# A change to a kernel

A Trainium2 kernel in raw Bass. Each change is traced through the code before it is run; then its result is given, and at the end why.

## The inputs

From the reference program:

~~~python
D_MODEL = 1024
BATCH = 1
SEQ = 512
DEPTH = 2
SSM_WIDTH = D_MODEL // 4
MLSTM_WIDTH = D_MODEL // 4
NSA_WIDTH = D_MODEL // 2
D_MIX = SSM_WIDTH + MLSTM_WIDTH + NSA_WIDTH
SSM_GROUP = 16
SSM_GROUPS = SSM_WIDTH // SSM_GROUP
SSM_STATE = 64
DT_MIN = 1e-3
DT_MAX = 1e-1
MLSTM_HEADS = 4
MLSTM_HEAD_DIM = MLSTM_WIDTH // MLSTM_HEADS
MLSTM_CHUNK = 128
MLSTM_CONV = 4
NSA_HEAD_DIM = 64
NSA_HEADS = NSA_WIDTH // NSA_HEAD_DIM
NSA_KV_GROUPS = 2
NSA_KV_WIDTH = NSA_KV_GROUPS * NSA_HEAD_DIM
CMP_BLOCK = 32
CMP_STRIDE = 16
CMP_HIDDEN = 256
SEL_BLOCK = 64
SEL_TOPN = 8
WINDOW = 256
Q_BLOCK = 128
FORCE_SCORE = 1e4
NEG_INF = -1e30
ROPE_THETA = 500000.0
ROPE_DIMS = NSA_HEAD_DIM // 4
D_FF = 4 * D_MODEL
EPS = 1e-6
D_IN = SSM_WIDTH + 4 * MLSTM_WIDTH + 2 * MLSTM_HEADS + NSA_WIDTH + 6 * NSA_KV_WIDTH + 3 * NSA_HEADS
kernel_name = 'hybrid_s5_mlstm_nsa_sandwich'
F32 = jnp.float32
~~~

The reference program's inputs, by name, type and shape:

~~~text
x: float32 [1, 512, 1024]
positions: int32 [1, 512]
ln_mix_pre: float32 [2, 1024]
ln_mix_post: float32 [2, 1024]
ln_mlp_pre: float32 [2, 1024]
ln_mlp_post: float32 [2, 1024]
w_in: float32 [2, 1024, 2592]
w_out: float32 [2, 1024, 1024]
ssm_lambda_re: float32 [2, 16, 64]
ssm_lambda_im: float32 [2, 16, 64]
ssm_b_re: float32 [2, 16, 64, 16]
ssm_b_im: float32 [2, 16, 64, 16]
ssm_c_re: float32 [2, 16, 16, 64]
ssm_c_im: float32 [2, 16, 16, 64]
ssm_d: float32 [2, 256]
ssm_log_dt: float32 [2, 16]
ssm_w_glu: float32 [2, 256, 256]
mlstm_conv: float32 [2, 4, 512]
mlstm_b_i: float32 [2, 4]
mlstm_b_f: float32 [2, 4]
cmp_pe_k: float32 [2, 32, 64]
cmp_w1_k: float32 [2, 2048, 256]
cmp_w2_k: float32 [2, 256, 64]
cmp_pe_v: float32 [2, 32, 64]
cmp_w1_v: float32 [2, 2048, 256]
cmp_w2_v: float32 [2, 256, 64]
gn_ssm: float32 [2, 256]
gn_mlstm: float32 [2, 256]
gn_nsa: float32 [2, 512]
mlp_w1: float32 [2, 1024, 4096]
mlp_w2: float32 [2, 4096, 1024]
~~~

## The kernel

This version passes the check below. Parts that the changes do not touch are left out, as marked.

~~~python
from contextlib import ExitStack
import concourse.bass as bass
from concourse import mybir
F32 = mybir.dt.float32
F32R = mybir.dt.float32r
I32 = mybir.dt.int32
ALU = mybir.AluOpType
ACT = mybir.ActivationFunctionType
AX = mybir.AxisListType.X
P = 128
DEPTH, D, T = 2, 1024, 512
NT = T // P
KD = D // P
SSM, MLS, NSA = D // 4, D // 4, D // 2
NG, GH, NP_ = 16, 16, 64
NJ = NG * NP_ // P
L = P
MH, HD, KCONV = 4, 64, 4
NH, NGR = NSA // HD, 2
R = NH // NGR
CB, CS_, CHID = 32, 16, 256
NCMP = T // CS_ - CB // CS_ + 1
WIN = 256
FF = 4 * D
EPS = 1e-6
NEG = -2.0 ** 99
THETA, ROT = 500000.0, HD // 8
D_IN = SSM + 4 * MLS + 2 * MH + NSA + 6 * NGR * HD + 3 * NH
ZF = SSM + 2 * MLS
ZT = D_IN - ZF
ZV, ZO, ZI, ZFG, ZQ = 0, MLS, 2 * MLS, 2 * MLS + MH, 2 * MLS + 2 * MH
ZKC = ZQ + NSA
GW = NGR * HD
ZVC, ZKS, ZVS, ZKW, ZVW = (ZKC + n * GW for n in range(1, 6))
ZG = ZKC + 6 * GW
R_PRE, R_MLP, R_GN, R_D, R_CONV = 0, 8, 16, 24, 26
R_PEK, R_PEV = R_CONV + 4 * KCONV, R_CONV + 4 * KCONV + CB // 2
R_LR = R_PEV + CB // 2
R_LI = R_LR + NJ
R_DT = 96
NROW = R_DT + NJ
TWO_PI = 6.283185307179586
# ... lines 43 to 45 left out
ROUND = 1.5 * 2.0 ** 23
ROUND13 = 1.5 * 2.0 ** 10
PI_IN = 3.1415925
NRAW, NSPLIT = 6, 4
(S_DT, S_X, S_MAG, S_TH, S_R, S_ABS, S_SIN, S_COS, S_ARE, S_AIM, S_DEN, S_RDEN, S_E, S_GRE, S_GIM, S_RHI, S_RLO,
 S_IRE, S_IIM, S_T0, S_T1, S_T2, S_T3) = range(23)
N_PARAMS = 23
COMPRESSED, SELECTED, WINDOW = range(3)
def key_tiles(i):
    return ([(SELECTED, n) for n in range(i + 1)] + [(WINDOW, n) for n in range(max(0, i - WIN // P), i + 1)]
            + [(COMPRESSED, 0)])
def reduce_angle(dve, link, out, angle, whole):
    link(dve.tensor_scalar(whole, angle, 1.0 / TWO_PI, ROUND, ALU.mult, ALU.add))
    link(dve.tensor_scalar(whole, whole, ROUND, None, ALU.subtract))
    for c in (C1, C2, C3):
        link(dve.scalar_tensor_tensor(out, whole, -c, angle, ALU.mult, ALU.add))
        angle = out
    link(dve.tensor_scalar(out, out, PI_IN, -PI_IN, ALU.min, ALU.max))
def absolute(dve, out, x):
    return dve.scalar_tensor_tensor(out, x, -1.0, x, ALU.mult, ALU.max)
def low(dve, g, fl, fh, sq_t, s):
    dve.wait_ge(s["f_hi"], g + 1)
    dve.tensor_tensor(fl[:, g % 16], sq_t[:, g % 2], fh[:, g % 16].bitcast(F32), ALU.subtract).then_inc(s["f_lo"], 1)
def weight_units(t, layer):
    units = []
    cols = [(0, 512), (512, ZF)] + [(ZF + a, min(ZF + a + 512, D_IN)) for a in range(0, ZT, 512)]
# ... lines 72 to 91 left out
def build(nc, t, out):
    ctx = ExitStack()
    with ctx:
        at = [nc.sbuf_base]
        place = {}
        def over(name, shape, under, dt=F32):
            return nc.alloc_sbuf_tensor_at(name, shape, dt, offset=place[under])
        def sb(name, shape, dt=F32):
            place[name] = at[0]
            size = 4
            for n in shape[1:]:
                size *= n
            size = (size + 31) // 32 * 32
            tensor = nc.alloc_sbuf_tensor_at(name, shape, dt, offset=at[0])
            at[0] += size
            return tensor
# ... lines 108 to 110 left out
        xl = sb("xl", [P, KD, T], F32R)
# ... lines 112 to 152 left out
        su = sb("su", [P, 2, T])
        qkr = sb("qkr", [P, 4, KCONV - 1 + T])
        ytok = over("ytok", [P, NT, MLS + NSA], "fbuf")
        work = at[0]
        vr = sb("vr", [P, NJ, T])
        vi = over("vi", [P, NJ, T], "fbuf")
        ctab = sb("ctab", [P, NJ, L + 1])
        stab = sb("stab", [P, NJ, L + 1])
# ... lines 161 to 169 left out
        assert at[0] <= work + NJ * T * 4
        tred = over("tred", [P, NJ, L + 1], "fbuf")
        at[0] = work
        qk = sb("qk", [P, 4, T])
        wT = sb("wT", [P, MH, T])
        kw = sb("kw", [P, NT, MH, HD])
        va = sb("va", [P, NT, MH, HD + 1])
        nu = sb("nu", [P, NT, MH, HD + 1])
        so = sb("so", [P, NT, MLS])
        rows = over("rows", [MH, 8, T], "xl")
        msr = sb("msr", [MH, NT])
        colt = sb("colt", [P, 4, NT, MH])
        cst = sb("cst", [P, 2, HD + 1])
        dec = sb("dec", [P, 2, NT])
        mden = sb("mden", [P, 2, NT, MH])
        mtmp = sb("mtmp", [P, MH, HD + 1])
        mls_end = at[0]
        at[0] = work
        qa = over("qa", [P, NT, R, NGR, HD], "xh")
        flat = over("flat", [P, 2, CB // 2, NGR, NCMP], "xl")
        qh = sb("qh", [P, R, T], F32R)
        ql = sb("ql", [P, R, T], F32R)
        ksh = sb("ksh", [P, 2, T], F32R)
        ksl = sb("ksl", [P, 2, T], F32R)
        kch = sb("kch", [P, P], F32R)
        kcl = sb("kcl", [P, P], F32R)
        vsw = sb("vsw", [P, 2, NT, NGR, HD + 1])
        vca = sb("vca", [P, NGR, HD + 1])
        rtmp = sb("rtmp", [P, 4, NT * NH * ROT])
        hg = sb("hg", [P, 4, NGR * NCMP])
        gate = sb("gate", [P, NT, 3 * NH])
        am = sb("am", [P, 2, 12])
        cf = sb("cf", [P, 2, 12])
        diag = over("diag", [P, 2, 3, R, P], "xl", F32R)
        pT = over("pT", [P, 4, R, P], "xh")
        prod = sb("prod", [P, 2, R, 3, HD])
        masked = sb("masked", [P, T])
        gsq = over("gsq", [P, NT, MLS + NSA], "qh")
        gst = over("gst", [P, 3, NT, 12], "mtmp")
        nsa_end = at[0]
        at[0] = shared
        fh = sb("fh", [P, FF // 2 // P, T], F32R)
        fl = sb("fl", [P, FF // 2 // P, T], F32R)
        act_t = sb("act_t", [P, 2, T])
        sq_t = sb("sq_t", [P, 2, T])
        mlp_end = at[0]
        ps = [ctx.enter_context(nc.psum_tensor(f"ps{n}", [P, 512], F32)) for n in range(8)]
        def sems(text):
            made = {name: ctx.enter_context(nc.semaphore(name)) for name in text.split()}
            numbers = [x.num for x in made.values()]
            assert numbers == list(range(numbers[0], numbers[0] + len(numbers)))
            return made, range(numbers[0], numbers[0] + len(numbers))
        once, _ = sems("x_landed pool_made rope_ready rope_trig setup_steps stored")
        s, layer_sems = sems("""
# ... lines 224 to 229 left out
            m_pad m_conv m_qk m_gateT m_fx m_ln m_rows m_exp m_colT m_bc m_cols m_arg m_w m_s m_p m_kT m_kw
            m_va n_va m_chunk m_state m_nu m_so m_out
            n_rope n_qa n_qT n_q n_ql n_kT n_kh n_k n_flat n_hid n_kcT n_kch n_kc n_gate
            n_score n_max n_diag n_shifted n_exp n_av n_o n_y
            g_sq g_ms g_rt g_y""")
        raw_landed = [s[f"raw_landed{n}"] for n in range(NRAW)]
        def chain(engine, semaphore):
            count = [0]
            def link(instruction):
                count[0] += 1
                instruction.then_inc(semaphore, 1)
                engine.wait_ge(semaphore, count[0])
            return link
        wmaskT_f = over("wmaskT_f", [P, 3, P], "z")
        cmaskT_f = over("cmaskT_f", [P, NT, P], "su")
        with nc.Block() as block:
            @block.sync
            def _(sp):
                sp.dma_start(h[:], t["x"][0].rearrange("(i p) d -> p i d", p=P)).then_inc(once["x_landed"], 16)
                sp.dma_start(posi[:], t["positions"][0].rearrange("(i p) -> p i", p=P),
                             allow_slow_non_contiguous=True).then_inc(once["x_landed"], 16)
                sp.wait_ge(once["x_landed"], 32)
            @block.gpsimd
            def _(pool):
                link = chain(pool, once["pool_made"])
                def keep_where(tile, pattern, base, mult, fill, op=ALU.is_ge):
                    link(pool.affine_select(out=tile, in_=tile, pattern=pattern, base=base,
                                            channel_multiplier=mult, compare_op=op, fill=fill))
                for tile, value in ((ident, 0.0), (mask, 0.0), (wmask, 0.0), (cmask, 0.0), (cvalid, 1.0), (nident, 0.0),
                                    (maskT, 0.0), (bones, 1.0 / GH), (sel, 0.0), (sel2, 0.0), (keep, 1.0),
                                    (prow, 0.0), (wmaskT_f, 0.0), (cmaskT_f, 0.0)):
                    link(pool.memset(tile[:], value))
                link(pool.memset(consts[:, 0:1], TWO_PI / 4))
                link(pool.memset(consts[:, 1:2], EPS))
                for n in range(ROT):
                    link(pool.memset(small[:, 0, n:n + 1], THETA ** (-2.0 * n / (2 * ROT))))
                keep_where(ident[:], [[-1, P]], 0, 1, 1.0, ALU.not_equal)
                keep_where(mask[:, 384:512], [[-1, P]], 0, 1, NEG)
                keep_where(wmask[:, 256:384], [[-1, P]], 0, 1, NEG)
                keep_where(wmask[:, 0:128], [[1, P]], -1, -1, NEG)
                keep_where(cmask[:], [[P, NT], [-CS_, 32]], 1 - CB, 1, NEG)
                keep_where(cvalid[:], [[0, 1]], 1 - CB, 1, 0.0)
                keep_where(nident[:], [[-1, P]], 0, 1, -1.0, ALU.not_equal)
                keep_where(wmaskT_f[:, 0], [[-1, P]], -1, 1, NEG)
                keep_where(wmaskT_f[:, 2], [[1, P]], 0, -1, NEG)
                keep_where(cmaskT_f[:], [[P, NT], [1, P]], 1 - CB, -CS_, NEG)
                keep_where(cmaskT_f[:], [[0, NT], [0, P]], NCMP - 1, -1, NEG)
                keep_where(maskT[:], [[1, P]], 0, -1, NEG)
                keep_where(bones[:].rearrange("p (b c) -> p b c", c=GH), [[-GH, P // GH], [0, GH]], 0, 1, 0.0)
                keep_where(bones[:].rearrange("p (b c) -> p b c", c=GH), [[GH, P // GH], [0, GH]], GH - 1, -1, 0.0)
                keep_where(sel[:], [[-1, MH], [0, P]], 0, 1, 1.0, ALU.not_equal)
                keep_where(sel2[:].rearrange("k a (b c) -> k a b c", b=2), [[-2, 2], [-1, 2], [0, HD]], 0, 1, 1.0,
                           ALU.not_equal)
                keep_where(keep[:].rearrange("k (a b) -> k a b", b=L), [[0, NT], [1, L]], 0, 0, 0.0, ALU.not_equal)
                link(pool.iota(stepi[:], [[1, L + 1]], base=0, channel_multiplier=0))
            N_POOL = 14 + 2 + ROT + 17 + 1
            @block.vector
            def _(dve):
                link = chain(dve, once["setup_steps"])
                dve.wait_ge(once["pool_made"], N_POOL)
                link(dve.tensor_copy(steps[:], stepi[:]))
                for parity in range(2):
                    link(dve.tensor_reduce(par[:, parity:parity + 1], bones[:, GH * parity:P:2 * GH], AX, ALU.add))
                link(dve.tensor_scalar(par[:, 0:2], par[:, 0:2], float(GH), None, ALU.mult))
                link(dve.tensor_scalar(par[:, 2:4], par[:, 0:2], -1.0, None, ALU.mult))
                link(dve.tensor_copy(identr[:], ident[:]))
                link(dve.tensor_scalar(onesr[:], ident[:], 0.0, 1.0, ALU.mult, ALU.add))
                link(dve.tensor_copy(wmaskT[:], wmaskT_f[:]))
                link(dve.tensor_copy(cmaskT[:], cmaskT_f[:]))
                dve.wait_ge(once["x_landed"], 32)
                link(dve.tensor_copy(posf[:], posi[:]))
                link(dve.tensor_tensor(sinr[:], posf[:].unsqueeze(2).to_broadcast([P, NT, ROT]),
                                       small[:, 0:1, :].to_broadcast([P, NT, ROT]), ALU.mult))
                reduce_angle(dve, link, sinr[:], sinr[:], cosr[:])
                absolute(dve, cosr[:], sinr[:]).then_inc(once["rope_ready"], 1)
            @block.scalar
            def _(act):
                act.wait_ge(once["rope_ready"], 1)
                act.activation(cosr[:], cosr[:], ACT.Sin, bias=consts[:, 0:1], scale=-1.0).then_inc(once["rope_trig"], 1)
                act.activation(sinr[:], sinr[:], ACT.Sin).then_inc(once["rope_trig"], 1)
                act.wait_ge(once["rope_trig"], 2)
        with nc.Fori(0, DEPTH) as layer:
            with nc.Block() as block:
                units, widths = weight_units(t, layer)
                splits = [n for n, unit in enumerate(units) if unit[1] == "split"]
                wholes = [n for n, unit in enumerate(units) if unit[1] == "whole"]
                order = {n: k for kind in (splits, wholes) for k, n in enumerate(kind)}
                N_SPLIT = len(splits)
                def unit_tile(n, ring=None):
                    return raw[:, n % NRAW, 0:units[n][2]]
                def landed(engine, n):
                    engine.wait_ge(raw_landed[n % NRAW], 16 * (n // NRAW + 1))
                blocks = []
                first = 0
                for n, width in enumerate(widths):
                    blocks.append((first, KD, n < 2, width))
                    first += KD
                for part in (("out",), ("up", "down"), ("up", "down")):
                    for what in part:
                        for _ in range(4 if what == "up" else 2):
                            deep = FF // 2 // P if what == "down" else KD
                            blocks.append((first, deep, what == "up", 512))
                            first += deep
                assert first == N_SPLIT
                B_IN, B_OUT = 0, 6
                B_UP, B_DOWN = (8, 14), (12, 18)
                N_IN = 6 * KD
                att = [(v, kind, n) for v in range(NT * NGR) for kind, n in key_tiles(v // NGR)]
                att_end = [sum(x[0] <= v for x in att) for v in range(NT * NGR)]
                N_VA = 1 + 2 * NT + 4
                @block.sync
                def _(sp):
                    def load(tile, src, slow=False):
                        params.append(sp.dma_start(tile, src, allow_slow_non_contiguous=slow).then_inc(s["params_landed"], 16))
                    params = []
                    for row, src in (
                        (R_PRE, t["ln_mix_pre"][layer].rearrange("(k p) -> k p", p=P)),
                        (R_MLP, t["ln_mlp_pre"][layer].rearrange("(k p) -> k p", p=P)),
                        (R_GN, t["gn_ssm"][layer].rearrange("(k p) -> k p", p=P)),
                        (R_GN + 2, t["gn_mlstm"][layer].rearrange("(k p) -> k p", p=P)),
                        (R_GN + 4, t["gn_nsa"][layer].rearrange("(k p) -> k p", p=P)),
                        (R_D, t["ssm_d"][layer].rearrange("(k p) -> k p", p=P)),
                        (R_CONV, t["mlstm_conv"][layer].rearrange("k (c p) -> (k c) p", p=P)),
                        (R_PEK, t["cmp_pe_k"][layer].rearrange("(j q) d -> j (q d)", q=2)),
                        (R_PEV, t["cmp_pe_v"][layer].rearrange("(j q) d -> j (q d)", q=2)),
                        (R_LR, t["ssm_lambda_re"][layer].rearrange("(j g) p -> j (g p)", g=2)),
                        (R_LI, t["ssm_lambda_im"][layer].rearrange("(j g) p -> j (g p)", g=2)),
                    ):
                        load(prow[row:row + src.shape[0], :], src)
                    load(dt8[R_DT:R_DT + NJ, :], t["ssm_log_dt"][layer].rearrange("(j g) -> j g", g=2), True)
                    load(bnat[:, 0], t["ssm_b_re"][layer].rearrange("(j g) p h -> (g p) j h", g=2))
                    load(bnat[:, 1], t["ssm_b_im"][layer].rearrange("(j g) p h -> (g p) j h", g=2))
                    load(cnat[:, 0], t["ssm_c_re"][layer].rearrange("(c g) h p -> (g h) c p", c=2))
                    load(cnat[:, 1], t["ssm_c_im"][layer].rearrange("(c g) h p -> (g h) c p", c=2))
                    load(gateb[:, 0:1], t["mlstm_b_i"][layer].unsqueeze(1), True)
                    load(gateb[:, 1:2], t["mlstm_b_f"][layer].unsqueeze(1), True)
                    load(wglu[:], t["ssm_w_glu"][layer].rearrange("(c p) n -> p c n", p=P))
                    load(w2c[:, 0], t["cmp_w2_k"][layer].rearrange("(c p) n -> p c n", p=P))
                    load(w2c[:, 1], t["cmp_w2_v"][layer].rearrange("(c p) n -> p c n", p=P))
                    load(gpost[:, 0], t["ln_mix_post"][layer].partition_broadcast(P))
                    load(gpost[:, 1], t["ln_mlp_post"][layer].partition_broadcast(P))
                    assert len(params) == N_PARAMS
                    for n, (src, kind, width) in enumerate(units):
                        if n >= NRAW:
                            before = n - NRAW
                            sp.wait_ge(s["w_lo" if units[before][1] == "split" else "whole_used"], order[before] + 1)
                        tile = unit_tile(n)
                        if kind == "whole":
                            tile = tile.rearrange("p (j c) -> p j c", j=2)
                        sp.dma_start(tile, src).then_inc(raw_landed[n % NRAW], 16)
                @block.gpsimd
                def _(pool):
                    def split_low(k):
                        pool.wait_ge(s["w_hi"], k + 1)
                        n = splits[k]
                        width = units[n][2]
                        pool.tensor_tensor(wl[:, k % NSPLIT, 0:width], unit_tile(n), wh[:, k % NSPLIT, 0:width].bitcast(F32),
                                           ALU.subtract).then_inc(s["w_lo"], 1)
                    pool.memset(qkr[:, :, 0:KCONV - 1], 0.0).then_inc(s["m_pad"], 1)
                    for k in range(N_IN):
                        split_low(k)
                    pool.wait_ge(s["s5_ypre"], 2)
                    pool.wait_ge(s["evacuated"], 6)
                    pool.memset(va[:], 1.0).then_inc(s["m_va"], 1)
                    pool.wait_ge(s["m_va"], 1)
                    for i in range(NT):
                        pool.tensor_copy(va[:, i, :, 0:HD], z[:, i, ZV:ZV + MLS].rearrange("p (h d) -> p h d", h=MH)).then_inc(
                            s["m_va"], 1)
                    pool_link = chain(pool, s["n_va"])
                    pool.wait_ge(s["n_rope"], 1)
                    pool_link(pool.memset(vsw[:], 1.0))
                    for n, a in enumerate((ZVS, ZVW)):
                        for i in range(NT):
                            pool_link(pool.tensor_copy(vsw[:, n, i, :, 0:HD],
                                                       z[:, i, a:a + GW].rearrange("p (g d) -> p g d", g=NGR)))
                    pool_link(pool.memset(kch[:].bitcast(F32), 0.0))
                    pool_link(pool.memset(kcl[:].bitcast(F32), 0.0))
                    pool_link(pool.memset(vca[:], 0.0))
                    pool_link(pool.memset(vca[0:NCMP, :, HD:HD + 1], 1.0))
                    for v in range(NT * NGR):
                        i, g = v // NGR, v % NGR
                        to = ytok[:, i, MLS + g * R * HD:MLS + (g + 1) * R * HD].rearrange("p (r d) -> p r d", r=R)
                        pool.wait_ge(s["n_o"], v + 1)
                        pool.tensor_tensor(to, prod[:, v % 2, :, 0], prod[:, v % 2, :, 1], ALU.add).then_inc(s["n_y"], 1)
                        pool.wait_ge(s["n_y"], 2 * v + 1)
                        pool.tensor_tensor(to, to, prod[:, v % 2, :, 2], ALU.add).then_inc(s["n_y"], 1)
                    for k in range(N_IN, N_SPLIT):
                        split_low(k)
                @block.scalar
                def _(act):
                    link = chain(act, s["act_steps"])
                    def split_high(k):
                        n = splits[k]
                        width = units[n][2]
                        landed(act, n)
                        if k >= NSPLIT:
                            act.wait_ge(s["w_used"], k - NSPLIT + 1)
                        act.activation(wh[:, k % NSPLIT, 0:width], unit_tile(n), ACT.Copy).then_inc(s["w_hi"], 1)
                    def splits_for(block_numbers, evacuate, hooks=()):
                        start = blocks[block_numbers[0]][0]
# ... lines 430 to 440 left out
                    def product_done(engine, b):
                        engine.wait_ge(s["w_used"], blocks[b][0] + blocks[b][1])
                    def mean_squares(n, src):
                        for i in range(NT):
                            if n or i:
                                act.wait_ge(s["ssq"], NT * n + i)
                            act.activation(junk[:], src[:, i], ACT.Square, accum_out=stat[:, 0, i:i + 1]).then_inc(s["ssq"], 1)
                        act.wait_ge(s["msq"], n + 1)
                        act.activation(stat[:, 2, :], stat[:, 1, :], ACT.Sqrt).then_inc(s["rms"], 1)
                    def turned_high(first, gains, count0):
                        for k in range(KD):
                            act.wait_ge(s["turned"], first + k + 1)
                            act.activation(xh[:, k], ps[k][:], ACT.Identity, scale=pcol[:, gains + k:gains + k + 1]).then_inc(
                                s["x_hi"], 1)
                    def take_in(b):
# ... lines 456 to 458 left out
                        if b == 0:
                            for n in range(2):
                                act.activation(su[:, n], ps[group + n][:], ACT.Copy)
                            for n in range(2):
                                last = act.activation(qkr[:, n, KCONV - 1:], ps[group + 2 + n][:], ACT.Copy)
                        elif b == 1:
                            for n in range(2):
                                last = act.activation(qkr[:, 2 + n, KCONV - 1:], ps[group + n][:], ACT.Copy)
                        else:
                            a = (b - 2) * 512
                            for i in range(NT):
                                last = act.activation(z[:, i, a:a + widths[b]], ps[group + i][:, 0:widths[b]], ACT.Copy)
                        last.then_inc(s["evacuated"], 1)
                    def take_half(b):
                        product_done(act, b)
                        for i in range(NT):
                            last = act.activation(fbuf[:, i, 512 * (b % 2):512 * (b % 2) + 512], ps[4 * (b % 2) + i][:], ACT.Copy)
                        last.then_inc(s["evacuated"], 1)
                    def s5_dt():
                        act.wait_ge(s["cols_ready"], 1)
                        act.activation(small[:, S_DT], pcol[:, R_DT:R_DT + NJ], ACT.Exp).then_inc(s["s5_dt"], 1)
                        act.wait_ge(s["s5_ang"], 1)
                        act.activation(small[:, S_MAG], small[:, S_X], ACT.Exp)
                        act.activation(small[:, S_SIN], small[:, S_R], ACT.Sin)
                        act.activation(small[:, S_COS], small[:, S_ABS], ACT.Sin, bias=consts[:, 0:1], scale=-1.0).then_inc(
                            s["s5_trig"], 1)
                    def s5_tables():
                        act.wait_ge(s["s5_phase"], 2)
                        act.activation(stab[:], tred[:], ACT.Sin).then_inc(s["s5_table"], 1)
                        act.activation(ctab[:], tang[:], ACT.Sin, bias=consts[:, 0:1], scale=-1.0).then_inc(s["s5_table"], 1)
# ... lines 489 to 506 left out
                    link(act.activation(rows[:, 6], rows[:, 6], ACT.Exp, scale=-1.0))
                    act.activation(rows[:, 6], rows[:, 6], ACT.Ln, bias=1.0).then_inc(s["m_ln"], 1)
                    act.wait_ge(s["m_rows"], 1)
                    act.activation(rows[:, 5:8], rows[:, 5:8], ACT.Exp).then_inc(s["m_exp"], 1)
                    for head in range(MH):
                        act.wait_ge(s["m_arg"], head + 1)
                        act.activation(wT[:, head], wT[:, head], ACT.Exp).then_inc(s["m_w"], 1)
                    act.wait_ge(s["n_rope"], 1)
                    act.activation(gate[:], z[:, :, ZG:ZG + 3 * NH], ACT.Sigmoid).then_inc(s["n_gate"], 1)
                    for i in range(NT):
                        act.activation(qa[:, i].rearrange("p r g d -> p g r d"),
                                       z[:, i, ZQ:ZQ + NSA].rearrange("p (g r d) -> p g r d", g=NGR, r=R),
                                       ACT.Copy).then_inc(s["n_qa"], 1)
                    for r in range(R):
                        act.wait_ge(s["n_qT"], r + 1)
                        act.activation(qh[:, r], ps[r][:], ACT.Copy).then_inc(s["n_q"], 1)
                    for n in range(2):
                        act.wait_ge(s["n_kT"], n + 1)
                        act.activation(ksh[:, n], ps[4 + n][:], ACT.Copy).then_inc(s["n_kh"], 1)
                    for n in range(4):
                        act.wait_ge(s["whole_used"], len(wholes) // 2 * (n // 2 + 1))
                        act.activation(hg[:, n], ps[n][:, 0:NGR * NCMP], ACT.Gelu_apprx_tanh).then_inc(s["n_hid"], 1)
                    act.wait_ge(s["n_kcT"], 1)
                    act.wait_ge(s["n_va"], N_VA)
                    act.activation(kch[:, 0:NCMP], ps[4][:, 0:NCMP], ACT.Copy).then_inc(s["n_kch"], 1)
                    for n in range(len(att)):
                        act.wait_ge(s["n_shifted"], n + 1)
                        if n >= 4:
                            act.wait_ge(s["n_av"], n - 3)
                        act.activation(pT[:, n % 4], ps[2 + n % 4][:].rearrange("p (r q) -> p r q", r=R), ACT.Exp,
                                       scale=HD ** -0.5).then_inc(s["n_exp"], 1)
                    for i in range(NT):
                        act.wait_ge(s["n_y"], 2 * NGR * (i + 1))
                        act.wait_ge(s["n_shifted"], len(att))
                        act.activation(gsq[:, i], ytok[:, i], ACT.Square).then_inc(s["g_sq"], 1)
                    act.wait_ge(s["g_ms"], 1)
                    act.activation(gst[:, 1], gst[:, 0], ACT.Sqrt).then_inc(s["g_rt"], 1)
                    for k in range(2):
                        act.activation(xh[:, k], su[:, k], ACT.Copy).then_inc(s["x_hi"], 1)
                    for k in range(2, KD):
                        act.wait_ge(s["turned"], KD + k - 1)
                        act.activation(xh[:, k], ps[k][:], ACT.Identity, scale=pcol[:, R_GN + k:R_GN + k + 1]).then_inc(
                            s["x_hi"], 1)
# ... lines 550 to 556 left out
                        def take(b):
                            product_done(act, b)
                            for n in range(4):
                                f = 4 * (b - B_UP[part]) + n
                                g = 16 * part + f
                                if g >= 2:
                                    act.wait_ge(s["f_sq"], g - 1)
                                act.activation(act_t[:, g % 2], ps[4 * (b % 2) + n][:], ACT.Relu).then_inc(s["f_relu"], 1)
                                if g >= 1 and f >= 1:
                                    high(g - 1)
                            if b == B_UP[part] + 3:
                                high(16 * part + 15)
                        return take
                    def high(g):
                        act.wait_ge(s["f_sq"], g + 1)
                        if g == 16:
                            product_done(act, B_DOWN[0] + 1)
                        act.activation(fh[:, g % 16], sq_t[:, g % 2], ACT.Copy).then_inc(s["f_hi"], 1)
                    def nothing(b):
                        pass
# ... lines 577 to 582 left out
                def _(dve):
                    link = chain(dve, s["dve_steps"])
                    def tt(out_, a, b, op):
                        return dve.tensor_tensor(out_, a, b, op)
                    def root_mean(n):
                        dve.wait_ge(s["ssq"], NT * (n + 1))
                        dve.tensor_scalar(stat[:, 1, :], stat[:, 0, :], 1.0 / D, EPS, ALU.mult, ALU.add).then_inc(s["msq"], 1)
                        dve.wait_ge(s["rms"], n + 1)
                        link(dve.reciprocal(stat[:, 1, :], stat[:, 2, :]))
                    def pre_norm(n):
                        root_mean(n)
                        for i in range(NT):
                            dve.tensor_scalar(fbuf[:, i], h[:, i], stat[:, 1, i:i + 1], None, ALU.mult).then_inc(s["normed"], 1)
                    def turned_low(first, gains):
                        for k in range(KD):
                            dve.wait_ge(s["x_hi"], first + k + 1)
                            dve.scalar_tensor_tensor(xl[:, k], ps[k][:], pcol[:, gains + k:gains + k + 1], xh[:, k].bitcast(F32),
                                                     ALU.mult, ALU.subtract).then_inc(s["x_lo"], 1)
                    def post_norm(n, which):
                        root_mean(n)
                        for i in range(NT):
                            link(dve.scalar_tensor_tensor(fbuf[:, i], fbuf[:, i], stat[:, 1, i:i + 1], gpost[:, which],
                                                          ALU.mult, ALU.mult))
                            tt(h[:, i], h[:, i], fbuf[:, i], ALU.add).then_inc(s["h_new"], 1)
                    def sm_(n):
                        return small[:, n]
# ... lines 609 to 672 left out
                    def by_chunk(ap):
                        return ap.rearrange("p (c l) -> p c l", c=NT)
                    def cos_sin(j):
                        return (ctab[:, j, 0:L].unsqueeze(1).to_broadcast(chunked),
                                stab[:, j, 0:L].unsqueeze(1).to_broadcast(chunked))
# ... lines 678 to 804 left out
                    def rope(x, heads):
                        shape = [P, NT, heads, ROT]
                        size = NT * heads * ROT
                        ts = [rtmp[:, n, 0:size].rearrange("p (i a c) -> p i a c", i=NT, a=heads) for n in range(4)]
                        cos_, sin_ = (v[:].unsqueeze(2).to_broadcast(shape) for v in (cosr, sinr))
                        x1, x2 = x[:, :, :, 0:ROT], x[:, :, :, ROT:2 * ROT]
                        tt(ts[0], x1, cos_, ALU.mult)
                        tt(ts[1], x2, sin_, ALU.mult)
                        tt(ts[2], x2, cos_, ALU.mult)
                        link(tt(ts[3], x1, sin_, ALU.mult))
                        tt(x1, ts[0], ts[1], ALU.subtract)
                        return tt(x2, ts[2], ts[3], ALU.add)
                    link(rope(z[:, :, ZQ:ZQ + NSA].rearrange("p i (a d) -> p i a d", d=HD), NH))
                    for a in (ZKC, ZKS, ZKW):
                        last = rope(z[:, :, a:a + GW].rearrange("p i (a d) -> p i a d", d=HD), NGR)
                        if a != ZKW:
                            link(last)
                    last.then_inc(s["n_rope"], 1)
                    for r in range(R):
                        dve.wait_ge(s["n_q"], r + 1)
                        tt(ql[:, r], ps[r][:], qh[:, r].bitcast(F32), ALU.subtract).then_inc(s["n_ql"], 1)
                    for n in range(2):
                        dve.wait_ge(s["n_kh"], n + 1)
                        tt(ksl[:, n], ps[4 + n][:], ksh[:, n].bitcast(F32), ALU.subtract).then_inc(s["n_k"], 1)
                    for kv, pe_row in ((0, R_PEK), (1, R_PEV)):
                        dve.wait_ge(s["n_kT"], 3 + kv)
                        for g in range(NGR):
                            src = ps[6 + kv][g * HD:(g + 1) * HD, :].rearrange("p (m q) -> p q m", q=CS_)
                            for q in range(2):
                                to = slice(q * HD, (q + 1) * HD)
                                for half in range(2):
                                    js = slice(half * 8, half * 8 + 8)
                                    last = tt(flat[to, kv, js, g, :], src[:, q::2, half:half + NCMP],
                                              pcol[to, pe_row + half * 8:pe_row + half * 8 + 8].unsqueeze(2).to_broadcast(
                                                  [HD, 8, NCMP]), ALU.add)
                        last.then_inc(s["n_flat"], 1)
                    dve.wait_ge(s["n_kch"], 1)
                    tt(kcl[:, 0:NCMP], ps[4][:, 0:NCMP], kch[:, 0:NCMP].bitcast(F32), ALU.subtract)
                    dve.tensor_copy(vca[0:NCMP, :, 0:HD], ps[5][0:NCMP, 0:GW].rearrange(
                        "p (g d) -> p g d", g=NGR)).then_inc(s["n_kc"], 1)
                    dve.wait_ge(s["n_gate"], 1)
                    def maxima(v, r):
                        i, slot = v // NGR, v % 2
                        width = (i + 1) * P
                        n_win = min(i + 1, WIN // P + 1)
                        dve.wait_ge(s["n_score"], R * v + r + 1)
                        for kind, scores_, msk in (
                            (COMPRESSED, ps[1][:, 384:384 + NCMP], cmask[:, i, 0:NCMP]),
                            (WINDOW, ps[1][:, 0:n_win * P], wmask[:, 384 - n_win * P:384]),
                            (SELECTED, ps[0][:, 0:width], mask[:, 512 - width:512]),
                        ):
                            last = dve.tensor_tensor_reduce(masked[:, 0:msk.shape[-1]], scores_, msk, 1.0, 3 * NEG,
                                                            ALU.add, ALU.max, am[:, slot, 3 * r + kind:3 * r + kind + 1])
                            if kind != SELECTED:
                                link(last)
                        last.then_inc(s["n_max"], 1)
                        dve.wait_ge(s["n_max"], R * v + r + 1)
                    def diagonals(v):
                        slot = v % 2
                        if v >= 2:
                            dve.wait_ge(s["n_shifted"], att_end[v - 2])
                        for kind in range(3):
                            shift = am[:, slot].rearrange("p (r k) -> p k r", k=3)[:, kind].unsqueeze(2)
                            last = tt(diag[:, slot, kind], nident[:].unsqueeze(1).to_broadcast([P, R, P]),
                                      shift.to_broadcast([P, R, P]), ALU.mult)
                        last.then_inc(s["n_diag"], 1)
                    def gated(v):
                        i, g, slot = v // NGR, v % NGR, v % 2
                        dve.wait_ge(s["n_av"], att_end[v])
                        if v >= 2:
# ... lines 875 to 888 left out
                        last.then_inc(s["n_o"], 1)
                    for v in range(NT * NGR + 1):
                        if v < NT * NGR:
                            for r in range(R):
                                maxima(v, r)
# ... lines 894 to 907 left out
                    for k in range(2):
                        dve.wait_ge(s["x_hi"], KD + k + 1)
                        tt(xl[:, k], su[:, k], xh[:, k].bitcast(F32), ALU.subtract).then_inc(s["x_lo"], 1)
                    for k in range(2, KD):
                        dve.wait_ge(s["x_hi"], KD + k + 1)
                        dve.scalar_tensor_tensor(xl[:, k], ps[k][:], pcol[:, R_GN + k:R_GN + k + 1], xh[:, k].bitcast(F32),
                                                 ALU.mult, ALU.subtract).then_inc(s["x_lo"], 1)
                    post_norm(1, 0)
                    dve.wait_ge(s["h_new"], NT)
# ... lines 917 to 938 left out
                def _(pe):
# ... lines 940 to 960 left out
                    def turn(src, k0, count, used):
                        for k in range(count):
                            for i in range(NT):
                                last = pe.transpose(ps[k0 + k][:, i * P:(i + 1) * P], src[:, i, k * P:(k + 1) * P], ident[:])
                            last.then_inc(s["turned"], 1)
# ... lines 966 to 1009 left out
                    for m in range(2):
                        pe.wait_ge(s["s5_sq"], m + 1)
                        pe.matmul(ps[4 + m][:], bones[:], tmp[:, m], start=True, stop=True).then_inc(s["s5_ms"], 1)
                    for n, a in enumerate((ZI, ZFG)):
                        for i in range(NT):
# ... lines 1015 to 1025 left out
                    for head in range(MH):
                        pe.matmul(ps[4 + head][:], sel[:, head], rows[:, 4], start=True, stop=True).then_inc(s["m_bc"], 1)
                    pe.wait_ge(s["m_qk"], 4)
                    for n in range(2):
# ... lines 1030 to 1044 left out
                    for c in range(NT):
                        span = slice(c * L, (c + 1) * L)
                        if c:
                            pe.wait_ge(s["m_nu"], c)
                            pe.wait_ge(s["m_state"], 2 * c - 1)
                        for head in range(MH):
                            if c == 0:
                                pe.wait_ge(s["m_p"], head + 1)
                            rows_ = slice(HD * (head % 2), HD * (head % 2) + HD)
                            cols = slice(head * W1, (head + 1) * W1)
                            last = pe.matmul(ps[0][:, cols], wT[:, head, span], va[:, c, head], start=True, stop=True)
                            if c:
                                cols = slice(head // 2 * W1, (head // 2 + 1) * W1)
                                last = pe.matmul(ps[1 + 2 * (head % 2)][:, cols], qk[rows_, head // 2, span],
                                                 cst[rows_, head // 2], start=True, stop=True)
                            if c < NT - 1:
                                a = head // 2
                                last = pe.matmul(ps[2][rows_, a * W1:(a + 1) * W1], kw[:, c, head], va[:, c, head], start=True,
                                                 stop=True)
                        last.then_inc(s["m_chunk"], 1)
                    pe.wait_ge(s["n_rope"], 1)
# ... lines 1066 to 1075 left out
                    for k, n in enumerate(wholes):
# ... lines 1077 to 1081 left out
                        for jj in range(2):
                            for c in range(2):
                                last = pe.matmul(ps[2 * kv + c][:, 0:NGR * NCMP],
                                                 raw[:, n % NRAW, jj * CHID + c * P:jj * CHID + (c + 1) * P],
                                                 flat[:, kv, j0 + jj].rearrange("p g n -> p (g n)"),
                                                 start=j0 + jj == 0, stop=j0 + jj == CB // 2 - 1)
                        last.then_inc(s["whole_used"], 1)
                    pe.wait_ge(s["n_hid"], 4)
                    pe.wait_ge(s["n_k"], 2)
                    for g in range(NGR):
                        blocks_ = slice(g * NCMP, (g + 1) * NCMP)
                        for c in range(2):
                            pe.matmul(ps[4][g * HD:(g + 1) * HD, 0:NCMP], w2c[:, 0, c], hg[:, c, blocks_], start=c == 0, stop=c == 1)
                        for c in range(2):
                            last = pe.matmul(ps[5][0:NCMP, g * HD:(g + 1) * HD], hg[:, 2 + c, blocks_], w2c[:, 1, c],
                                             start=c == 0, stop=c == 1)
                    last.then_inc(s["n_kcT"], 1)
                    pe.wait_ge(s["n_kc"], 1)
                    def scores(v, r):
                        i, g = v // NGR, v % NGR
                        n_win = min(i + 1, WIN // P + 1)
                        if v or r:
                            pe.wait_ge(s["n_max"], R * v + r)
                        rows_ = slice(g * HD, (g + 1) * HD)
                        q = qh[rows_, r, i * P:(i + 1) * P]
                        pe.matmul(ps[0][:, 0:(i + 1) * P], q, ksh[rows_, 0, 0:(i + 1) * P], start=True, stop=True)
                        pe.matmul(ps[1][:, 0:n_win * P], q, ksh[rows_, 1, (i + 1 - n_win) * P:(i + 1) * P], start=True,
                                  stop=True)
                        pe.matmul(ps[1][:, 384:384 + 32], q, kch[rows_, 0:32], start=True, stop=True).then_inc(
                            s["n_score"], 1)
                    def shifted(n):
                        v, kind, tile = att[n]
                        i, g, slot = v // NGR, v % NGR, v % 2
                        rows_ = slice(g * HD, (g + 1) * HD)
                        cols = slice(tile * P, (tile + 1) * P)
                        pe.wait_ge(s["n_diag"], v + 1)
                        if n >= 4:
                            pe.wait_ge(s["n_exp"], n - 3)
                        bank = ps[2 + n % 4][:].rearrange("p (r q) -> p r q", r=R)
                        if kind == COMPRESSED:
                            kh, kl = kch[rows_, :], kcl[rows_, :]
                        else:
                            kh, kl = (x[rows_, kind - SELECTED, cols] for x in (ksh, ksl))
                        q_high, q_low = (x[rows_, :, i * P:(i + 1) * P] for x in (qh, ql))
                        pe.matmul(bank, kh, q_high, start=True, stop=False)
                        pe.matmul(bank, kh, q_low, start=False, stop=False)
                        pe.matmul(bank, kl, q_high, start=False, stop=False)
                        msk = None
                        if kind == COMPRESSED:
                            msk = cmaskT[:, i]
                        elif tile == i:
                            msk = wmaskT[:, 2]
                        elif kind == WINDOW and tile == i - WIN // P:
                            msk = wmaskT[:, 0]
                        if msk is not None:
                            pe.matmul(bank, identr[:], msk.unsqueeze(1).to_broadcast([P, R, P]), start=False, stop=False)
                        pe.matmul(bank, onesr[:], diag[:, slot, kind], start=False, stop=True).then_inc(
                            s["n_shifted"], 1)
                    def values(n):
                        v, kind, tile = att[n]
                        g = v % NGR
                        pe.wait_ge(s["n_exp"], n + 1)
                        first = n == 0 or att[n - 1][0] != v
                        if first and v:
                            pe.wait_ge(s["n_o"], v)
                        final = n + 1 == att_end[v]
                        val = vca[:, g] if kind == COMPRESSED else vsw[:, kind - SELECTED, tile, g]
                        for r in range(R):
                            col = (3 * (r % 2) + kind) * (HD + 1)
                            last = pe.matmul(ps[6 + r // 2][:, col:col + HD + 1], pT[:, n % 4, r], val,
                                             start=first and r % 2 == 0, stop=final and r % 2 == 1,
                                             skip_group_check=True)
                        last.then_inc(s["n_av"], 1)
                    pe.wait_ge(s["n_va"], N_VA)
                    for r in range(R):
                        scores(0, r)
                    for n in range(len(att) + 2):
                        if n < len(att):
                            shifted(n)
                        if n >= 2:
                            values(n - 2)
                        if n < len(att) and att[n][0] + 1 < NT * NGR:
                            v = att[n][0]
                            begin = att_end[v - 1] if v else 0
# ... lines 1166 to 1191 left out
            def _(sp):
                sp.dma_start(out[0].rearrange("(i p) d -> p i d", p=P), h[:]).then_inc(once["stored"], 16)
                sp.wait_ge(once["stored"], 16)
def kernel(**inputs):
# ... lines 1196 to 1200 left out
    for name, value in inputs.items():
        a = np.ascontiguousarray(value)
        arrays[f"in_{name}"] = a
        tensors[name] = nc.dram_tensor(f"in_{name}", a.shape, mybir.dt.from_np(a.dtype), kind="ExternalInput").ap()
    out = nc.dram_tensor("out", (1, T, D), F32, kind="ExternalOutput").ap()
# ... lines 1206 to 1209 left out
~~~

## The check

Each version is built for the chip and then run in the instruction-level simulator with its race detector on. The run must end, and the outputs must be finite and agree with the reference within bounds. A version can fail by a data race, a semaphore race, a deadlock, NaN or inf, wrong values, a read of memory that it has not written, or a refusal by the build. The simulator fills memory that was never written with NaN and refuses most reads of bytes that still belong to an earlier tile.

## Change 1, to the kernel above

~~~diff
--- before.py
+++ after.py
@@ -189,10 +189,8 @@
         flat = over("flat", [P, 2, CB // 2, NGR, NCMP], "xl")
         qh = sb("qh", [P, R, T], F32R)
         ql = sb("ql", [P, R, T], F32R)
-        ksh = sb("ksh", [P, 2, T], F32R)
-        ksl = sb("ksl", [P, 2, T], F32R)
-        kch = sb("kch", [P, P], F32R)
-        kcl = sb("kcl", [P, P], F32R)
+        ksh = over("ksh", [P, 2, NGR, T], "qkr", F32R)
+        ksl = sb("ksl", [P, 2, NGR, T], F32R)
         vsw = sb("vsw", [P, 2, NT, NGR, HD + 1])
         vca = sb("vca", [P, NGR, HD + 1])
         rtmp = sb("rtmp", [P, 4, NT * NH * ROT])
@@ -201,6 +199,10 @@
         am = sb("am", [P, 2, 12])
         cf = sb("cf", [P, 2, 12])
         diag = over("diag", [P, 2, 3, R, P], "xl", F32R)
+        place["behind diag"] = place["xl"] + 2 * 3 * R * P * 4
+        kch = over("kch", [P, NGR, P], "behind diag", F32R)
+        place["behind kch"] = place["behind diag"] + NGR * P * 4
+        kcl = over("kcl", [P, NGR, P], "behind kch", F32R)
         pT = over("pT", [P, 4, R, P], "xh")
         prod = sb("prod", [P, 2, R, 3, HD])
         masked = sb("masked", [P, T])
@@ -336,7 +338,7 @@
                 N_IN = 6 * KD
                 att = [(v, kind, n) for v in range(NT * NGR) for kind, n in key_tiles(v // NGR)]
                 att_end = [sum(x[0] <= v for x in att) for v in range(NT * NGR)]
-                N_VA = 1 + 2 * NT + 4
+                N_VA = 4 + 1 + 2 * NT + 2
                 @block.sync
                 def _(sp):
                     def load(tile, src, slow=False):
@@ -397,13 +399,13 @@
                             s["m_va"], 1)
                     pool_link = chain(pool, s["n_va"])
                     pool.wait_ge(s["n_rope"], 1)
+                    for keys in (ksh, ksl, kch, kcl):
+                        pool_link(pool.memset(keys[:].bitcast(F32), 0.0))
                     pool_link(pool.memset(vsw[:], 1.0))
                     for n, a in enumerate((ZVS, ZVW)):
                         for i in range(NT):
                             pool_link(pool.tensor_copy(vsw[:, n, i, :, 0:HD],
                                                        z[:, i, a:a + GW].rearrange("p (g d) -> p g d", g=NGR)))
-                    pool_link(pool.memset(kch[:].bitcast(F32), 0.0))
-                    pool_link(pool.memset(kcl[:].bitcast(F32), 0.0))
                     pool_link(pool.memset(vca[:], 0.0))
                     pool_link(pool.memset(vca[0:NCMP, :, HD:HD + 1], 1.0))
                     for v in range(NT * NGR):
@@ -522,13 +524,20 @@
                         act.activation(qh[:, r], ps[r][:], ACT.Copy).then_inc(s["n_q"], 1)
                     for n in range(2):
                         act.wait_ge(s["n_kT"], n + 1)
-                        act.activation(ksh[:, n], ps[4 + n][:], ACT.Copy).then_inc(s["n_kh"], 1)
+                        act.wait_ge(s["n_va"], 4)
+                        for g in range(NGR):
+                            rows_ = slice(g * HD, (g + 1) * HD)
+                            last = act.activation(ksh[rows_, n, g], ps[4 + n][rows_, :], ACT.Copy)
+                        last.then_inc(s["n_kh"], 1)
                     for n in range(4):
                         act.wait_ge(s["whole_used"], len(wholes) // 2 * (n // 2 + 1))
                         act.activation(hg[:, n], ps[n][:, 0:NGR * NCMP], ACT.Gelu_apprx_tanh).then_inc(s["n_hid"], 1)
                     act.wait_ge(s["n_kcT"], 1)
                     act.wait_ge(s["n_va"], N_VA)
-                    act.activation(kch[:, 0:NCMP], ps[4][:, 0:NCMP], ACT.Copy).then_inc(s["n_kch"], 1)
+                    for g in range(NGR):
+                        rows_ = slice(g * HD, (g + 1) * HD)
+                        last = act.activation(kch[rows_, g, 0:NCMP], ps[4][rows_, 0:NCMP], ACT.Copy)
+                    last.then_inc(s["n_kch"], 1)
                     for n in range(len(att)):
                         act.wait_ge(s["n_shifted"], n + 1)
                         if n >= 4:
@@ -825,7 +834,10 @@
                         tt(ql[:, r], ps[r][:], qh[:, r].bitcast(F32), ALU.subtract).then_inc(s["n_ql"], 1)
                     for n in range(2):
                         dve.wait_ge(s["n_kh"], n + 1)
-                        tt(ksl[:, n], ps[4 + n][:], ksh[:, n].bitcast(F32), ALU.subtract).then_inc(s["n_k"], 1)
+                        for g in range(NGR):
+                            rows_ = slice(g * HD, (g + 1) * HD)
+                            last = tt(ksl[rows_, n, g], ps[4 + n][rows_, :], ksh[rows_, n, g].bitcast(F32), ALU.subtract)
+                        last.then_inc(s["n_k"], 1)
                     for kv, pe_row in ((0, R_PEK), (1, R_PEV)):
                         dve.wait_ge(s["n_kT"], 3 + kv)
                         for g in range(NGR):
@@ -839,7 +851,9 @@
                                                   [HD, 8, NCMP]), ALU.add)
                         last.then_inc(s["n_flat"], 1)
                     dve.wait_ge(s["n_kch"], 1)
-                    tt(kcl[:, 0:NCMP], ps[4][:, 0:NCMP], kch[:, 0:NCMP].bitcast(F32), ALU.subtract)
+                    for g in range(NGR):
+                        rows_ = slice(g * HD, (g + 1) * HD)
+                        tt(kcl[rows_, g, 0:NCMP], ps[4][rows_, 0:NCMP], kch[rows_, g, 0:NCMP].bitcast(F32), ALU.subtract)
                     dve.tensor_copy(vca[0:NCMP, :, 0:HD], ps[5][0:NCMP, 0:GW].rearrange(
                         "p (g d) -> p g d", g=NGR)).then_inc(s["n_kc"], 1)
                     dve.wait_ge(s["n_gate"], 1)
@@ -1102,27 +1116,25 @@
                         n_win = min(i + 1, WIN // P + 1)
                         if v or r:
                             pe.wait_ge(s["n_max"], R * v + r)
-                        rows_ = slice(g * HD, (g + 1) * HD)
-                        q = qh[rows_, r, i * P:(i + 1) * P]
-                        pe.matmul(ps[0][:, 0:(i + 1) * P], q, ksh[rows_, 0, 0:(i + 1) * P], start=True, stop=True)
-                        pe.matmul(ps[1][:, 0:n_win * P], q, ksh[rows_, 1, (i + 1 - n_win) * P:(i + 1) * P], start=True,
+                        q = qh[:, r, i * P:(i + 1) * P]
+                        pe.matmul(ps[0][:, 0:(i + 1) * P], q, ksh[:, 0, g, 0:(i + 1) * P], start=True, stop=True)
+                        pe.matmul(ps[1][:, 0:n_win * P], q, ksh[:, 1, g, (i + 1 - n_win) * P:(i + 1) * P], start=True,
                                   stop=True)
-                        pe.matmul(ps[1][:, 384:384 + 32], q, kch[rows_, 0:32], start=True, stop=True).then_inc(
+                        pe.matmul(ps[1][:, 384:384 + 32], q, kch[:, g, 0:32], start=True, stop=True).then_inc(
                             s["n_score"], 1)
                     def shifted(n):
                         v, kind, tile = att[n]
                         i, g, slot = v // NGR, v % NGR, v % 2
-                        rows_ = slice(g * HD, (g + 1) * HD)
                         cols = slice(tile * P, (tile + 1) * P)
                         pe.wait_ge(s["n_diag"], v + 1)
                         if n >= 4:
                             pe.wait_ge(s["n_exp"], n - 3)
                         bank = ps[2 + n % 4][:].rearrange("p (r q) -> p r q", r=R)
                         if kind == COMPRESSED:
-                            kh, kl = kch[rows_, :], kcl[rows_, :]
+                            kh, kl = kch[:, g], kcl[:, g]
                         else:
-                            kh, kl = (x[rows_, kind - SELECTED, cols] for x in (ksh, ksl))
-                        q_high, q_low = (x[rows_, :, i * P:(i + 1) * P] for x in (qh, ql))
+                            kh, kl = (x[:, kind - SELECTED, g, cols] for x in (ksh, ksl))
+                        q_high, q_low = (x[:, :, i * P:(i + 1) * P] for x in (qh, ql))
                         pe.matmul(bank, kh, q_high, start=True, stop=False)
                         pe.matmul(bank, kh, q_low, start=False, stop=False)
                         pe.matmul(bank, kl, q_high, start=False, stop=False)
~~~

### Trace

1. The hunks in order.
- H1: `ksh` becomes [P,2,NGR,T] F32R placed over `qkr`; `ksl` becomes [P,2,NGR,T] in the work area; `kch` and `kcl` leave the work area.
- H2: `kch` and `kcl` become [P,NGR,P], placed inside `xl` behind `diag`.
- H3: `N_VA` changes from 1+8+4 to 4+1+8+2.
- H4: GpSimd zeroes `ksh`, `ksl`, `kch`, `kcl` right after `pool.wait_ge(s["n_rope"], 1)`; the two later memsets go.
- H5: ScalarE writes `ksh` and `kch` per group on 64 partitions and gains `act.wait_ge(s["n_va"], 4)`.
- H6, H7: VectorE writes `ksl` and `kcl` per group.
- H8: `scores` and `shifted` contract over 128 partitions with zero-padded keys.

2. The `n_va` count. Before: the `vsw` memset (1), 2·NT = 8 copies, then memsets of `kch`, `kcl`, `vca`, `vca` (4), total 13. After: 4 + 1 + 8 + 2 = 15 = `N_VA`. Each link waits for its own increment, so value 4 means that the four key memsets have completed. The count agrees.

3. Bytes in `xl`, per partition. `xl` is KD·T·4 = 16384 bytes.
- `diag`: 2·3·4·128·4 = 12288, bytes 0 to 12288.
- `kch`: 2·128·4 = 1024, bytes 12288 to 13312.
- `kcl`: bytes 13312 to 14336, still inside `xl`.
- `rows`: 8·512·4 = 16384 on partitions 0 to 3, all of `xl`.
- `flat`: NCMP = 32 − 2 + 1 = 31, so 2·16·2·31·4 = 7936, bytes 0 to 7936.

`kch` and `kcl` miss `flat` and `diag`. They overlap `rows[:, 6]`, which spans 12288 to 14336.

4. Is `rows` dead when the memsets run? `n_rope` is incremented by the last rope instruction on VectorE, after the mLSTM section of that engine. ScalarE last touches `rows[:, 5:8]` in the Exp that increments `m_exp`. The consumers of `m_exp`, TensorE's reads of `rows` and VectorE's mLSTM waits are left out. The printed TensorE read `rows[:, 4]` spans 8192 to 10240 and is not hit. No race shows in the printed lines here. TensorE's reads of `xl` for the input projection are covered by `pool.wait_ge(s["evacuated"], 6)`.

5. The size of `ksh` against `qkr`. `qkr` is 4·(3 + 512)·4 = 8240 bytes, rounded by `sb` to 8256. `ksh` is 2·2·512·4 = 8192 bytes. It fits and does not reach `work`. The readers of `qkr` (the convolution) are left out. `pe.wait_ge(s["m_qk"], 4)` precedes the chunk loop, which puts the convolution early in the mLSTM section and ahead of the rope.

6. The next layer's use of `qkr`. `pool.memset(qkr[:, :, 0:KCONV - 1], 0.0)` runs at the start of every trip and `take_in` writes `qkr[:, n, KCONV - 1:]` for n = 0..3. Every byte of `qkr` is written again under its own name before the convolution of layer 1, so no key data leaks into it.

7. The new layout of the work area, as offsets from `work`.
- NSA after the change: `qh` 0 to 8192, `ql` 8192 to 16384, `ksl` 16384 to 24576, `vsw` (2·4·2·65·4 = 4160) 24576 to 28736, `vca` (520, padded to 544) to 29280, `rtmp` (4096) 29280 to 33376, `hg` (992) to 34368, `gate` (384) to 34752.
- mLSTM: `qk` 0 to 8192, `wT` to 16384, `kw` to 20480, `va` (4160) to 24640, `nu` to 28800, `so` to 32896, `msr` to 32928, `colt` to 33184, `cst` (544) to 33728, `dec` to 33760, `mden` to 33888, `mtmp` (1040, padded to 1056) to 34944.
- NSA before the change: `ksh` 16384, `ksl` 20480, `kch` 24576, `kcl` 25088, `vsw` 25600 to 29760, `vca` to 30304, `rtmp` to 34400.

Everything from `vsw` on moves down by 1024 bytes and the area shrinks.

8. Does the move expose live mLSTM data? `rtmp` now lies over `so`, `msr`, `colt` and part of `cst`. It is written by VectorE in `rope`, after that engine's mLSTM code. TensorE's last read of `cst` ends in `m_chunk`, whose waits are left out. The memset of `ksl` covers `kw` and `va`, last read by the chunk matmuls. It waits on `n_rope`, the same guard under which the old `kch` memset hit `va` bytes 24576 to 24640. Whether `n_rope` follows `m_chunk` = 4 rests on lines left out; `nu` is built from those matmuls on VectorE ahead of the rope.

9. `gst` lies over `mtmp` at 33888, size 3·4·12·4 = 576, to 34464. It now overlaps `hg` and the first 96 bytes of `gate`. Both are NSA tensors: `hg` is dead after `n_kcT`, and `gate` is read in `gated`, which is partly left out. VectorE writes `gst[:, 0]` after its attention loop; ScalarE writes `gst[:, 1]` (34080 to 34272, inside `hg`) after `g_ms`; `gst[:, 2]` touches `gate`. ScalarE waits for `n_y` = 4·(i+1) before each Square, so all `gated` calls have signalled `n_o` before the last one. `gsq` over `qh` is 12288 bytes and unchanged.

10. Order of the key writes. ScalarE waits `n_va` ≥ 4 before writing `ksh`, so the zeroing comes first. VectorE writes `ksl` after `n_kh`, which follows that wait. The two activations for g = 0, 1 write disjoint partitions, and only the second increments `n_kh`; the Trainium skill, page "PSUM — Partial Sum Buffer", states that ScalarE and VectorE queues are strict FIFO. `kch` waits on `N_VA`, `kcl` on `n_kch`, and TensorE on `n_kc`, signalled by the copy behind the two `kcl` writes. No cycle forms: `n_va` 1..4 needs only `n_rope`.

11. Partitions and banks. In each new `tt`, the output, the PSUM input and the SBUF input all start at partition 0 or all at 64, with one PSUM input. VectorE reads `ps[4]` for n = 0 while ScalarE reads `ps[5]` for n = 1, a different bank. `pe.wait_ge(s["n_k"], 2)` still guards the reuse of `ps[4]` and `ps[5]`; `n_k` and `n_kh` still end at 2.

12. The values. `qa` is [.., R, NGR, HD], so `qh[:, r]` holds group 0 on partitions 0 to 63 and group 1 on 64 to 127, all written. For g = 1, `ksh[:, 0, 1]` holds keys on 64 to 127 and zeros on 0 to 63, so the sum over 128 partitions equals the former sum over 64. For v = 7 (i = 3, g = 1): moving operand [128, 512], window columns 128 to 512, `kch[:, 1, 0:32]` with column 31 zero. In `shifted` the stationary operand is [128,128] and the moving one [128,4,128].

13. Is float32r production legal? `ksh` and `ksl` are now partly produced by a memset through `.bitcast(F32)` and read by float32r matmuls. Zero is exact in either form. `kch` and `kcl` were already zeroed this way and read whole by `shifted`. On a builder check beyond that, the Trainium skill does not say.

14. After attention, `xl[:, 6]` (12288 to 14336) is written only after `x_hi`, which follows `act.wait_ge(s["n_shifted"], len(att))`. The last reads of `kch` and `kcl` are complete by then.

15. Weighing. No printed line shows a certain fault. The riskiest new access is the early zeroing of `ksh`, `ksl`, `kch` and `kcl` over `qkr`, `kw`, `va` and `rows[:, 6]`. It is closed by `pool.wait_ge(s["n_rope"], 1)` before it and `act.wait_ge(s["n_va"], 4)` after it. A race with unseen mLSTM lines remains possible, and a build refusal less so. The forecast is a pass.

Verdict before the run: it passes the check (chance of passing: 77 in 100).

### Result

The version passed the check.

## Why change 1 passed

A near version failed with a data race:

~~~text
RaceCondition: Single-core race (core 0)
WRITE(vca_127) without proper synchronization with prior op WRITE(vca_127) which is Pool instruction #115, but this WRITE is only synchronized with Pool instructions through #114.
Prior Instruction I-1680 :  PL Memset wait:S[n_va]>=13 out=[dt.float32@vca_127_set:[[130, 128], [1, 130]]] mode=Const constant=0  update:S[n_va]++1
Current Instruction I-3686 : DVE TensorCopy out=[dt.float32@vca_127_set:[[130, 31], [65, 2], [1, 64]]] in=[dt.float32@ps5_set:[[512, 31], [1, 128]]]  update:S[n_kc]++1
~~~

From that version to this one:

~~~diff
--- before.py
+++ after.py
@@ -339,5 +339,5 @@
                 att = [(v, kind, n) for v in range(NT * NGR) for kind, n in key_tiles(v // NGR)]
                 att_end = [sum(x[0] <= v for x in att) for v in range(NT * NGR)]
-                N_VA = 1 + 2 * NT + 4
+                N_VA = 4 + 1 + 2 * NT + 2
                 @block.sync
                 def _(sp):
~~~

The weak place is the `n_va` count. The GpSimd chain now has four key memsets, the `vsw` memset, 2·NT = 8 copies and two `vca` memsets: 4 + 1 + 8 + 2 = 15. `pool_link(pool.memset(vca[:], 0.0))` is link 14; it waits on `n_va` ≥ 13, as the message prints for I-1680.

VectorE's `dve.tensor_copy(vca[0:NCMP, :, 0:HD], ...)` has no `n_va` wait of its own. It waits on `n_kch`, which ScalarE increments only after `act.wait_ge(s["n_va"], N_VA)`. With `N_VA = 4 + 1 + 2 * NT + 2` that wait covers link 14, so the zeroing completes before the copy.

The near version kept `N_VA = 1 + 2 * NT + 4` = 13, which is met when the last `vsw` copy completes. The message says so: the copy I-3686 is synchronized with Pool instructions through #114, and the memset is #115. A late memset could zero the compressed values; `pe.wait_ge(s["n_va"], N_VA)` would likewise miss the ones column of link 15 (not run).

The rule: to cover a link of a counted chain such as `n_va`, a wait value must count up to that link's own increment. The count comes from the code; the Trainium skill, page "Trainium Architecture — The Big Picture", states that engines synchronize only through semaphores. The orders against mLSTM data behind `n_rope` rest on left-out lines and on a simulator pass.

On a chip. No chip run of this version is shown, and a pass in the simulator leaves that open.

The trace in hindsight. Step 2 decided it, recounting the chain to 15 = `N_VA`. Step 10 named the wait on `N_VA` for `kch` and on `n_kch` for `kcl` but did not follow it to the `vca` copy, where the near version raced. Steps 4, 5 and 8 rested on left-out mLSTM lines for the early zeroing over `rows[:, 6]`, `qkr`, `kw` and `va`; step 9 rested on unprinted writes of `gst` and the partly printed `gated`. The pass settles, for the simulator, that these do not race, and that the build accepts the memsets through `.bitcast(F32)` doubted in step 13.

To carry over. When links are added to, removed from or moved within a counted semaphore chain such as `n_va`, recount the total and each intermediate wait value. Then follow every consumer that depends on the count only through another engine's semaphore, as the `vca` copy does through `n_kch`.
